# A change to a kernel

A Trainium2 kernel in raw Bass. Each change is traced through the code before it is run; then its result is given, and at the end why.

## The inputs

From the reference program:

~~~python
D_MODEL = 1024
BATCH = 1
SEQ = 512
DEPTH = 1
MIX_WIDTH = D_MODEL
GLA_HEADS = 4
GLA_DV = MIX_WIDTH // 2 // GLA_HEADS
GLA_DK = GLA_DV // 2
GLA_GATE_RANK = 16
GLA_GATE_NORM = 16.0
GLA_CHUNK = 64
SWA_HEAD_DIM = 64
SWA_Q_HEADS = MIX_WIDTH // 2 // SWA_HEAD_DIM
SWA_KV_HEADS = 2
SWA_BLOCK = 128
SWA_WINDOW = 128
REL_BUCKETS = 32
REL_MAX_DIST = 128
D_FF = 4 * D_MODEL
NORM_EPS = 1e-6
COL_SIZES = (
    GLA_HEADS * GLA_DK,
    GLA_HEADS * GLA_DK,
    GLA_HEADS * GLA_DV,
    GLA_HEADS * GLA_DV,
    2 * GLA_GATE_RANK,
    SWA_Q_HEADS * SWA_HEAD_DIM,
    SWA_KV_HEADS * SWA_HEAD_DIM,
    SWA_KV_HEADS * SWA_HEAD_DIM,
)
IN_COLS = int(sum(COL_SIZES))
SPLITS = [int(s) for s in np.cumsum(COL_SIZES)[:-1]]
DEPTH_2 = 2
HEAD_DIM = 64
Q_HEADS = 8
KV_HEADS = 2
GROUP = Q_HEADS // KV_HEADS
ATTN_WIDTH = Q_HEADS * HEAD_DIM
KV_WIDTH = KV_HEADS * HEAD_DIM
WINDOW = 128
BLOCK = 128
POOL_WIDTH = D_MODEL - ATTN_WIDTH
POOL_WINDOWS = (2, 4, 8, 16)
CONV_K = 31
def setup_inputs(seed=0):
    out = dict(first_inputs(seed))
    for name, value in second_inputs(seed + 1).items():
        if name != "x":
            out[name + "_2"] = value
    return out
def setup_inputs(seed=0):
    import zlib
    import numpy as np
    out = dict(_drawn_inputs(seed))
    spreads = {}
    factors = {'gla_norm': 2.888,
     'swa_sink': 64.0,
     'norm_mix_post': 2.937,
     'norm_mlp_pre': 10.244,
     'norm_mlp_post': 13.203,
     'a_sinks_2': 24.874,
     'c_dw_b_2': 15.511,
     'c_ln_b_2': 48.02,
     'pre_norm_2': 2.671,
     'post_norm_2': 11.351,
     'b_pool_scale_2': 3.141,
     'c_ln_g_2': 18.327}
    for name, (base, spread) in spreads.items():
        noise = np.random.default_rng([zlib.crc32(name.encode()), seed]).standard_normal(out[name].shape)
        drawn = base * np.exp(spread * noise) if base else spread * noise
        out[name] = __import__('jax').numpy.asarray(drawn.astype(out[name].dtype))
    for name, factor in factors.items():
        out[name] = (out[name] * factor).astype(out[name].dtype)
    return out
~~~

## The kernel

This version passes the check below. Parts that the changes do not touch are left out, as marked.

~~~python
import numpy as np
import concourse.bass as bass
from concourse import mybir
from contextlib import ExitStack
F32 = mybir.dt.float32
F32R = mybir.dt.float32r
I32 = mybir.dt.int32
ALU = mybir.AluOpType
ACT = mybir.ActivationFunctionType
AX = mybir.AxisListType
P = 128
TOK = 512
NBLK = TOK // P
D = 1024
KT = D // P
# ... lines 16 to 23 left out
STEPS = NBLK * 4
# ... lines 25 to 130 left out
class Chain:
    def __init__(self, eng, sem):
        self.eng, self.sem, self.n, self.reg, self.per = eng, sem, 0, None, 0
    def link(self, ins):
        self.n += 1
        ins.then_inc(self.sem, 1)
        self.eng.wait_ge(self.sem, self.n if self.reg is None else self.reg * self.per + self.n)
# ... lines 138 to 142 left out
def block_kernel(nc, a, out):
    ctx = ExitStack()
    with ctx:
        top = [(nc.sbuf_base + 31) // 32 * 32]
        def at(name, shape, offset, dt=F32):
# ... lines 148 to 153 left out
        def sem(name):
            return ctx.enter_context(nc.semaphore(name))
# ... lines 156 to 168 left out
        ident, ones = ident_ones[:, 0:P], ident_ones[:, P:2 * P]
# ... lines 170 to 181 left out
        o1 = m1("o1", [P, KT, TOK])
# ... lines 183 to 192 left out
        sA = arena_alloc(late)
        bias1 = sA("bias1", [P, 8, BAND1])
        qs1 = sA("qs1", [P, 4, TOK])
        k1 = sA("k1", [P, TOK])
        k1x = sA("k1x", [P, TOK])
        v1 = sA("v1", [P, TOK])
        v1_tok = sA("v1_tok", [P, NBLK, P])
# ... lines 200 to 206 stand in the diff
        kint_f = sA("kint_f", [P, 2, TOK])
        eb = sA("eb", [P, TOK])
        gx, gl, bb = sq[:, 0, :], sq[:, 1, :], sq_sum
        gA = arena_alloc(late)
        S = gA("S", [P, 2, 2, NCH, P])
# ... lines 212 to 223 left out
        o2 = eA("o2", [P, KT, TOK])
# ... lines 225 to 233 left out
        oq2 = eA("oq2", [P, 4, P])
# ... lines 235 to 276 left out
        ps6 = ctx.enter_context(nc.psum_tensor("ps6", [P, 512], F32))
        ps7 = ctx.enter_context(nc.psum_tensor("ps7", [P, 512], F32))
        psTf = psT[:, :, :].rearrange("p a b -> p (a b)")
        def xsum(t):
            return (psT[:, 0, :], psT[:, 1, :], ps6[:, :])[t % 3]
# ... lines 282 to 318 left out
        qk_done = sem("qk_done")
        logits_done = sem("logits_done")
        negmax_done = sem("negmax_done")
        exp_done = sem("exp_done")
# ... lines 323 to 328 stand in the diff
        vaT_done = sem("vaT_done")
        vatok_done = sem("vatok_done")
        gate_ps = sem("gate_ps")
        gx_done = sem("gx_done")
# ... lines 333 to 361 left out
        gated_oq = sem("gated_oq")
# ... lines 363 to 408 left out
        block = ctx.enter_context(nc.Block())
        def qdec(d, t):
            return (qdec_f, qa)[d][:, t, :]
        def kint(d, t):
# ... lines 413 to 423 stand in the diff
        def first_steps(c):
            return [("pair", c), ("evacuate", c, 0), ("evacuate", c, 1), ("split", c + 2),
                    ("evacuate", c + 1, 0), ("evacuate", c + 1, 1), ("split", c + 3),
                    ("tile", c + 2, 0), ("tile", c + 2, 1)]
        def mixer1_steps():
            steps = first_steps(0)
            steps += [("keys_values", 0), ("split", 4), ("tile", 3, 1)]
            k = 0
            for c in (4, 5, 6, 7, 8):
                for m, half in enumerate(half_tiles(c)[:2 if c == 8 else 4]):
                    work = [half]
                    if m == 0 and c < 9:
                        work.insert(0, ("split_hi", c + 1))
                    if m == 1 and c < 9:
                        work.insert(0, ("split_lo", c + 1))
                    if c in (6, 7) and m % 2:
                        work.append(("gla_values", 2 * (c - 6) + m // 2))
                    if k >= 8 and k % 3 == 2:
# ... lines 442 to 448 stand in the diff
                      ("gla_A", 0), rest[3], ("gla_A", 1), ("gla_out", 0), rest[4],
                      ("gla_A", 2), ("gla_out", 1), ("gla_sum", 0), rest[5],
                      ("gla_A", 3), ("gla_out", 2), ("gla_sum", 1), ("attention_halves", 0),
                      ("gla_out", 3), ("gla_sum", 2)]
            return steps
        def mixer2_steps():
            steps = [("wtile", N_KV, 0), ("wsplit", N_Q, 0), ("wtile", N_KV, 1), ("wsplit", N_Q, 1),
# ... lines 456 to 459 left out
            for k in range(STEPS + 2):
                work = [halves_left[k]] if k < len(halves_left) else []
                if k in splits:
                    work.insert(0, ("wsplit",) + splits[k])
                if k in (1, 3, 5, 7):
# ... lines 465 to 480 stand in the diff
        def mixer_tile(c, j):
            e = 2 * c + j if c < 3 else (6 if c == 3 else 2 * c - 1 + j)
            return e, 2 + j if c == 1 else (0 if c == 3 else j)
        @block.sync
        def _(sp):
            def wait_slot(c):
                if isinstance(c, int) and c < 2:
                    return
                sp.wait_ge(lo_done, c - 1)
            def load(slot, w, n0, rows0=0, width=CW):
                rows = w[rows0:rows0 + D, :].rearrange("(k p) n -> p k n", p=P)
                for kk in (slice(0, KT // 2), slice(KT // 2, KT)):
                    sp.dma_start(raw[:, slot, kk, 0:width], rows[:, kk, bass.ds(n0, width)])\
                      .then_inc(raw_ready[slot], 16)
            w_in, w_out, w_up, w_down = a["w_in"][0], a["w_out"][0], a["w_up"][0], a["w_down"][0]
            for c, n0 in enumerate((QS, QS + CW, KS, ZA, QA, KA, VA, VA + CW, GA, GA + CW)):
                wait_slot(c)
                load(c % 2, w_in, n0, 0, P if n0 == ZA else CW)
                if c == 0:
                    for b in range(NBLK):
                        sp.dma_start(x_tok[:, b, :], a["x"][0, b * P:(b + 1) * P, :]).then_inc(x_in[b], 16)
            c_in, a_in = a["c_w_in_2"][0], a["a_w_in_2"][0]
            def load_chunk(n, w, parts, rows0=0):
                slot = n % 2
                if n == N_O0:
                    sp.wait_ge(lo_done, C_END)
                elif n == N_O1:
                    sp.wait_ge(tile_done[1], C_END)
                else:
                    sp.wait_ge(wtile_done, CHUNK_END[n - 2])
                rows = w[rows0:rows0 + D, :].rearrange("(k p) n -> p k n", p=P)
                for piece in ((1, 0) if n == N_O0 else (0, 1)):
                    kk = slice(4 * piece, 4 * piece + 4)
                    for at_, n0, width in parts:
                        sp.dma_start(wl[slot][:, kk, at_:at_ + width], rows[:, kk, n0:n0 + width])\
                          .then_inc(wraw[slot][piece], 16)
            def gain(dst, vector, arrived):
                sp.dma_start(dst, bass.AP(vector.tensor, vector.offset, [[0, P], [1, D]])).then_inc(arrived, 16)
            load_chunk(N_O0, w_out, ((0, 0, 512),))
            load_chunk(N_O1, w_out, ((0, 512, 512),))
            sp.wait_ge(og_done, 4)
            sp.wait_ge(Am_done, 8)
            gain(gpost[:, :], a["norm_mix_post"][0], gain_in)
            gain(gpre[:, :], a["norm_mlp_pre"][0], gain_in)
            sp.wait_ge(act_lo_done, 16)
            for b in range(NBLK):
                sp.dma_start(rt[:, b, :], a["x"][0, b * P:(b + 1) * P, :]).then_inc(x2_in[b], 16)
            for q in range(4):
                for j in range(2):
                    load_chunk(up_chunk(q, j), w_up, ((0, D * q + 512 * j, 512),))
                if q == 1:
                    sp.wait_ge(un_done, NBLK)
# ... lines 533 to 538 left out
            sp.wait_ge(uT_done, 2 * 2 * NBLK)
            sp.dma_start(sink2[:, :], bass.AP(a["a_sinks_2"].tensor, 0, [[0, P], [1, 8]])).then_inc(mix2_in, 16)
            sp.dma_start(bias2[:, :, :], a["alibi"]).then_inc(mix2_in, 16)
            sp.dma_start(pw[:, :, :], a["b_pool_w_2"][0].rearrange("g c d -> c g d")).then_inc(mix2_in, 16)
            sp.dma_start(wcnt[:, :, :], a["shapes"][:, 4 * P + TOK:4 * P + TOK + 64]
                         .rearrange("p (g n) -> p g n", g=4)).then_inc(mix2_in, 16)
            load_chunk(N_Q, a_in, ((0, AQ, 512),))
# ... lines 546 to 552 stand in the diff
            sp.wait_ge(ob_done, 4)
            gain(gpost4[:, :], a["post_norm_2"][1], gain4_in)
            conv_w = a["c_dw_w_2"]
            sp.dma_start(tap_rows[:, :], conv_w[0, :, 0, :]).then_inc(taps_in, 16)
            for m in range(PASSES):
                sp.dma_start(tap_sets[32 * m:32 * m + 32, :].rearrange("p (j c) -> p j c", j=4),
                             bass.AP(conv_w.tensor, 4 * m * D, [[32, 32], [D, 4], [1, 32]])).then_inc(taps_in, 16)
            sp.dma_start(pattern[:, :], a["shapes"][:, 4 * P + TOK + 64:4 * P + TOK + 96]).then_inc(taps_in, 16)
            def shift(t):
                sp.wait_ge(evD_done, evacs_before(TILE_AT[N_AB, 0], "D") + t + 1)
                if t >= 2:
                    sp.wait_ge(petap_done, t - 1)
                sp.dma_start(glu_dram[t], glu[:, t % 4, :]).then_inc(glu_out, 16)
                sp.wait_ge(glu_out, 16 * (t + 1))
                for j in range(4):
                    sp.dma_start(shifted[32 * j:32 * j + 32, t % 2, :, :],
# ... lines 569 to 576 left out
            sp.wait_ge(un_done, 3 * NBLK)
# ... lines 578 to 594 left out
            for b in range(NBLK):
                sp.wait_ge(res_done, 3 * NBLK + b + 1)
                sp.dma_start(out[0, b * P:(b + 1) * P, :], rt[:, b, :]).then_inc(out_done, 16)
            sp.wait_ge(out_done, 16 * NBLK)
        @block.tensor
        def _(pe):
# ... lines 601 to 631 left out
            for b in range(NBLK):
# ... lines 633 to 641 left out
                if b == 0:
                    pe.wait_ge(vec_in, 16)
                    pe.transpose(ps7[:, 0:V_N], vec_rows[:, :], ident[0:V_N, 0:V_N]).then_inc(vec_ps, 1)
            pe.wait_ge(rel_in, 2 * 16)
            pe.wait_ge(gatew_set, 1)
            pe.matmul(ps6[0:8, :], relw[:, :], hot[:, :], start=True, stop=True).then_inc(relf_ps, 1)
            def token_sums(n):
# ... lines 649 to 651 left out
                pe.matmul(ps7[:, :], ones[:, :], sq[:, 1, :], start=False, stop=True).then_inc(rsum_done, 1)
# ... lines 653 to 705 left out
            def turn_block(s, b):
                pe.wait_ge(un_done, NBLK * s + b + 1)
                for g in range(2):
# ... lines 709 to 712 left out
                    for k in range(4 * g, 4 * g + 4):
                        last = pe.transpose(psT[:, g, (k % 4) * P:(k % 4 + 1) * P], un[:, b % 2, k * P:(k + 1) * P],
                                            ident[:, :])
                    last.then_inc(uT_done, 1)
            def turn_conv(t):
# ... lines 718 to 720 left out
                for b in range(NBLK):
                    last = pe.transpose(ps7[:, b * P:(b + 1) * P], ct[:, t % 2, b * P:(b + 1) * P], ident[:, :])
# ... lines 723 to 755 left out
            def turn_hidden(b):
# ... lines 757 to 759 left out
                dst = (ps6, ps7)[b % 2]
                for k in range(4):
                    last = pe.transpose(dst[:, k * P:(k + 1) * P], zq[:, b % 2, k * P:(k + 1) * P], ident[:, :])
                last.then_inc(hT_ps, 1)
            def gla_sum(h):
# ... lines 765 to 774 stand in the diff
                pvs, keys = 16 * layer + before(layer, at, "pv"), before(layer, at, "gla_keys")
                if pvs:
                    pe.wait_ge(oq_done, pvs)
# ... lines 778 to 786 stand in the diff
                    pe.wait_ge(vatok_done, values)
                if gates:
                    pe.wait_ge(gx_done, gates)
            def mixer_step_pe(layer, step, at):
# ... lines 791 to 800 left out
                elif what == "keys_values":
# ... lines 802 to 806 left out
                    for b in range(NBLK):
                        last = pe.transpose(ps7[:, b * P:(b + 1) * P], VT[layer][:, b * P:(b + 1) * P], ident[:, :])
                    last.then_inc(vT_done, 1)
                elif what == "qk":
                    n, hp, k = i // 4, i % 4, 16 * layer + i
                    kbs, _ = window(layer, n)
# ... lines 813 to 818 left out
                    for j in range(2):
                        keys = KH[layer] if hp // 2 == j else KX[layer]
                        h64 = slice(64 * j, 64 * j + 64)
                        last = pe.matmul(acc[:, 2 + j, 0:len(kbs) * P], QH[layer][h64, hp, n * P:(n + 1) * P],
                                         keys[h64, kbs[0] * P:(kbs[-1] + 1) * P], start=True, stop=True)
                    last.then_inc(qk_done, 1)
                elif what == "transpose":
                    n, k = i // 4, 16 * layer + i
                    kbs, _ = window(layer, n)
# ... lines 828 to 830 left out
                    for b in range(len(kbs)):
                        for j in range(2):
                            last = pe.transpose(psTf[:, (2 * b + j) * P:(2 * b + j + 1) * P],
                                                LG[layer][:, i % 2, j, 1 + b * P:1 + (b + 1) * P], ident[:, :])
                    last.then_inc(pT_done, 1)
                elif what == "pv":
                    n, hp, k = i // 4, i % 4, 16 * layer + i
                    g = hp // 2
                    kbs, _ = window(layer, n)
                    pe.wait_ge(pTs_done, k + 1)
                    if i == 0:
                        pe.wait_ge(vtok_done, layer + 1)
# ... lines 843 to 863 stand in the diff
                    ps7_free(layer, at)
                    for b in range(NBLK):
                        last = pe.transpose(ps7[:, b * P:(b + 1) * P], vaf[:, i % 2, b * P:(b + 1) * P], ident[:, :])
                    last.then_inc(vaT_done, 1)
                elif what == "gla_gate":
# ... lines 869 to 872 left out
                    ps7_free(layer, at)
                    pe.matmul(ps7[:, :], gate_w[:, d, t * P:(t + 1) * P], zz[:, :], start=True, stop=True)\
                      .then_inc(gate_ps, 1)
                elif what == "gla_keys":
                    pe.wait_ge(ks_done, i + 1)
                    ps6_free(layer, at)
                    for b in range(NBLK):
                        last = pe.transpose(ps6[:, b * P:(b + 1) * P], bb[:, b * P:(b + 1) * P], ident[:, :])
                    last.then_inc(kT_done, 1)
                elif what == "gla_dS":
                    pe.wait_ge(kst_done, 4)
                    pe.wait_ge(vatok_done, 4)
                    pe.wait_ge(pTs_done, STEPS)
                    pe.wait_ge(logits_done, STEPS)
# ... lines 887 to 929 left out
                            last = pe.matmul(psT[:, bank, nn], S[h64, t, d, n, :], qdec(d, t)[h64, nn],
                                             start=False, stop=n == NCH - 1)
                    last.then_inc(og_done, 1)
                elif what == "gla_sum":
# ... lines 934 to 940 stand in the diff
                        dst = (ps6[:, :], ps7[:, :], psT[:, 0, :], psT[:, 1, :])[g]
                        pe.matmul(dst, pw[:, g, :], uu[:, g, UPAD:], start=True, stop=True).then_inc(yb_ps, 1)
            for at, step in enumerate(STEPS_OF[0]):
                mixer_step_pe(0, step, at)
# ... lines 945 to 995 left out
            for at, step in enumerate(STEPS_OF[1]):
                mixer_step_pe(1, step, at)
            pe.wait_ge(logits_done, 2 * STEPS)
# ... lines 999 to 1014 left out
            for k in range(KT):
                pe.transpose(ps6[:, k * TAPS:(k + 1) * TAPS], tap_rows[:, k * P:(k + 1) * P], ident[0:TAPS, 0:TAPS])
            pe.transpose(ps6[:, KT * TAPS:KT * TAPS + 32 * PASSES], tap_sets[:, :],
                         ident[0:32 * PASSES, 0:32 * PASSES]).then_inc(taps_ps, 1)
# ... lines 1019 to 1054 left out
        def _(pool):
            chain = Chain(pool, pool_step)
# ... lines 1057 to 1077 left out
            def mixer_step_pool(layer, step):
                what, i = step[0], step[1]
                k = 16 * layer + i
                if what == "gla_scaled":
# ... lines 1082 to 1084 left out
                    if d == 0:
                        pool.wait_ge(enb_done, i + 1)
                        pool.tensor_tensor(kint(d, t), ka[:, t, :], gx[:, :], ALU.mult).then_inc(kint_done, 1)
                    pool.wait_ge(ek_done, i + 1)
                    pool.tensor_tensor(bb[:, :], ka[:, t, :], gl[:, :], ALU.mult).then_inc(ks_done, 1)
                    if d == 1:
                        pool.wait_ge(ks_done, i + 1)
                        pool.tensor_tensor(kint(d, t), ka[:, t, :], gx[:, :], ALU.mult).then_inc(kint_done, 1)
                elif what == "gla_dS" and i == 0:
                    pool.wait_ge(vtok_done, 1)
                    pool.wait_ge(pv_done, STEPS)
# ... lines 1096 to 1123 left out
            for t in range(KT):
                if t >= 2:
                    pool.wait_ge(petap_done, t - 1)
                pool.tensor_tensor(tapw[:, t % 2, :, :].rearrange("p (m c) n -> p m c n", m=PASSES),
                                   pattern.rearrange("p (m c n) -> p m c n", m=1, c=1).to_broadcast([P, PASSES, 4, 32]),
                                   ptaps[:, :, 4 * t:4 * t + 4].rearrange("p m (c n) -> p m c n", n=1)
                                   .to_broadcast([P, PASSES, 4, 32]), ALU.mult).then_inc(tapw_done, 1)
# ... lines 1131 to 1137 left out
        def _(act):
            chain = Chain(act, act_step)
# ... lines 1140 to 1146 left out
            def split(c):
# ... lines 1148 to 1155 left out
                if isinstance(c, int) and c == 3:
                    act.activation(w_hi[:, slot, :, 0:P], raw[:, slot, :, 0:P], ACT.Copy).then_inc(hi_done, 1)
                else:
                    act.activation(w_hi[:, slot, :, :], raw[:, slot, :, :], ACT.Copy).then_inc(hi_done, 1)
# ... lines 1160 to 1177 left out
            def halves(tensor, order, wait):
                for k in order:
                    wait(act, k)
                    act.activation(act_hi[:, k, :], tensor[:, k, :], ACT.Copy).then_inc(act_hi_done, 1)
            def hi(n, piece):
                slot, kk, cols = n % 2, slice(4 * piece, 4 * piece + 4), slice(0, chunk_width(n))
                act.wait_ge(wraw[slot][piece], 16 * sum(chunk_dmas(q) for q in range(slot, n + 1, 2)))
                act.activation(wh[slot][:, kk, cols], wl[slot][:, kk, cols], ACT.Copy).then_inc(whi_done, 1)
# ... lines 1186 to 1198 left out
            def post_scale(s, b):
                act.wait_ge(half_sq, 8 * s + 4 + b + 1)
                act.wait_ge(half_bias, s + 1)
                chain.link(act.activation(ssq[:, s, 12 + b:13 + b], ssq[:, s, 4 + b:5 + b], ACT.Ln,
# ... lines 1203 to 1205 left out
            def pre_scale(s, b):
# ... lines 1207 to 1210 left out
                chain.link(act.activation(ssq[:, s, 20 + b:21 + b], ssq[:, s, 16 + b:17 + b], ACT.Ln,
# ... lines 1212 to 1214 left out
            def hi_turned(s, b):
                for g in range(2):
                    act.wait_ge(uT_done, 2 * (NBLK * s + b) + g + 1)
                    act.activation(act_hi[:, 4 * g:4 * g + 4, b * P:(b + 1) * P],
                                   psT[:, g, :].rearrange("p (k n) -> p k n", k=4), ACT.Copy).then_inc(hiT_done, 1)
# ... lines 1220 to 1233 left out
            def mixer_step_act(layer, step):
# ... lines 1235 to 1240 left out
                elif what == "keys_values":
# ... lines 1242 to 1245 left out
                    act.activation(KX[layer][64:128, :], KH[layer][0:64, :], ACT.Copy).then_inc(kx_done, 1)
                    act.activation(KX[layer][0:64, :], KH[layer][64:128, :], ACT.Copy).then_inc(kx_done, 1)
                    act.wait_ge(vT_done, layer + 1)
                    act.activation(VTOK[layer][:, :, :], ps7[:, :].rearrange("p (b n) -> p b n", b=NBLK), ACT.Copy)\
# ... lines 1250 to 1256 left out
                                       accum_out=SM[layer][:, i % 2, j, 2:3]).then_inc(exp_done, 1)
                elif what == "transpose":
                    w = len(window(layer, i // 4)[0]) * 2 * P
                    act.wait_ge(pT_done, k + 1)
                    if k >= 1:
# ... lines 1262 to 1271 stand in the diff
                                   ACT.Copy).then_inc(vatok_done, 1)
                elif what == "gla_gate":
                    d, t = i % 2, i // 2
                    act.wait_ge(gx_done, i + 1)
                    if i >= 1:
                        act.wait_ge(ks_done, i)
                    chain.link(act.activation(gl[:, :], gx[:, :], ACT.Abs))
                    chain.link(act.activation(gl[:, :], gl[:, :], ACT.Exp, scale=-1.0))
# ... lines 1280 to 1289 left out
                elif what == "gla_keys":
                    act.wait_ge(kT_done, i + 1)
                    act.activation(kst(i % 2, i // 2), ps6[:, :].rearrange("p (b n) -> p b n", b=NBLK), ACT.Copy)\
                       .then_inc(kst_done, 1)
                elif what == "gla_out":
                    act.wait_ge(og_done, i + 1)
                    act.activation(o1[:, i, :], psT[:, i % 2, :], ACT.Copy).then_inc(og_out, 1)
                    act.wait_ge(og_out, i + 1)
                    if i >= 2:
                        act.wait_ge(ogsum_done, i - 1)
                    act.activation(sq[:, i % 2, :], o1[:, i, :], ACT.Square).then_inc(ogsq_done, 1)
                elif what == "gla_sum":
# ... lines 1302 to 1313 stand in the diff
                    exp_ln_tables()
                    halves(o2, (4, 5, 6, 7), lambda e, k: e.wait_ge(ob_done, k - 3))
            def head_scale(h):
                rr = (bb, eb)[h % 2]
# ... lines 1318 to 1320 left out
                chain.link(act.activation(rr[:, :], (ps6, ps7)[h % 2][:, :], ACT.Ln, bias=eps[:, 0:1], scale=1.0 / P))
# ... lines 1322 to 1324 left out
            act.activation(vec[:, :], ps7[:, 0:V_N], ACT.Copy).then_inc(vec_done, 1)
# ... lines 1326 to 1328 left out
            act.activation(relF[:, :], ps6[0:8, :], ACT.Copy).then_inc(relf_sb, 1)
            act.wait_ge(relf_sb, 1)
            act.dma_start(relF_dram, relF[:, :].rearrange("h (r n) -> h r n", r=1).to_broadcast([8, REPEAT, TOK]))\
# ... lines 1332 to 1350 left out
            halves(o1, (0, 1, 2, 3), lambda e, k: e.wait_ge(og_gated, k + 1))
# ... lines 1352 to 1357 left out
            def hidden(e, m, dst):
                act.wait_ge(wtile_done, e + 1)
                act.activation(zr[:, m % 2, :], acc[:, TILES[e][2], :], ACT.Relu).then_inc(zr_done, 1)
                if dst is not None:
                    act.wait_ge(evD_done, evacs_before(e, "D") + 1)
                    act.activation(dst, zq[:, m % 2, :], ACT.Copy).then_inc(hhi_done, 1)
            def hi_hidden_turned(b):
                act.wait_ge(hT_ps, b + 1)
                act.activation(hid_hi[:, 0:4, b * P:(b + 1) * P],
                               (ps6, ps7)[b % 2][:, :].rearrange("p (k n) -> p k n", k=4), ACT.Copy).then_inc(hhi_done, 1)
# ... lines 1368 to 1418 left out
            def conv_out(t):
                act.wait_ge(convT_ps, t + 1)
                act.activation(convT[:, :, t * P:(t + 1) * P], ps7[:, :].rearrange("p (b n) -> p b n", b=NBLK),
                               ACT.Copy).then_inc(convT_done, 1)
# ... lines 1423 to 1428 left out
            act.activation(taps_all[:, :], ps6[:, 0:KT * TAPS + 32 * PASSES], ACT.Copy).then_inc(taps_done, 1)
# ... lines 1430 to 1489 left out
        def _(dve):
            chain = Chain(dve, dve_step)
# ... lines 1492 to 1498 left out
            def evac_scaled(c, j, bank, dst, rows=P):
                dve.wait_ge(tile_done[j], c + 1)
                dve.tensor_tensor(dst, acc[0:rows, bank, :], R[0:rows, :], ALU.mult).then_inc(evac_done, 1)
# ... lines 1502 to 1539 left out
            def half_gained(s, c, b):
# ... lines 1541 to 1544 left out
                if s == 1:
                    dve.tensor_tensor(yg[:, b, half], yg[:, b, half], gains[:, half], ALU.mult).then_inc(gain_step, 1)
# ... lines 1547 to 1552 left out
            def new_resid(s, b):
# ... lines 1554 to 1560 left out
                dve.scalar_tensor_tensor(out=rt[:, b, :], in0=yg[:, b, :], scalar=ssq[:, s, 12 + b:13 + b],
                                         in1=rt[:, b, :], op0=ALU.mult, op1=ALU.add).then_inc(res_done, 1)
            def normed(s, b):
# ... lines 1564 to 1567 left out
                dve.scalar_tensor_tensor(out=un[:, b % 2, :], in0=rt[:, b, :], scalar=ssq[:, s, 20 + b:21 + b],
                                         in1=gpre[:, :], op0=ALU.mult, op1=ALU.mult).then_inc(un_done, 1)
# ... lines 1570 to 1602 left out
            def mixer_step_dve(layer, step):
# ... lines 1604 to 1620 left out
                elif what == "softmax":
                    n, hp = i // 4, i % 4
                    kbs, b0 = window(layer, n)
                    w = len(kbs) * P
                    lg, sm = LG[layer][:, i % 2, :, :], SM[layer][:, i % 2, :, :]
# ... lines 1626 to 1633 left out
                    dve.tensor_copy(lg[:, :, 0], SINK[layer][:, 2 * hp:2 * hp + 2]).then_inc(sink_set, 1)
                    dve.scalar_tensor_tensor(out=lg[:, :, 1:1 + w], in0=acc[:, 2:4, 0:w], scalar=QSCALE,
                                             in1=BIAS[layer][:, 2 * hp:2 * hp + 2, b0:b0 + w],
                                             op0=ALU.mult, op1=ALU.add).then_inc(logits_done, 1)
                    dve.wait_ge(logits_done, k + 1)
                    dve.wait_ge(sink_set, k + 1)
                    chain.link(dve.tensor_reduce(sm[:, :, 0], lg[:, :, 0:1 + w], AX.X, ALU.max))
                    dve.tensor_scalar(sm[:, :, 1], sm[:, :, 0], -1.0, None, ALU.mult).then_inc(negmax_done, 1)
# ... lines 1642 to 1654 stand in the diff
                        dve.tensor_tensor(oq2[:, :, :], oq2[:, :, :],
                                          ga2[:, i // 4, :].rearrange("p (h n) -> p h n", h=4), ALU.mult)\
                           .then_inc(gated_oq, 1)
                elif what == "gla_gate":
                    d, t = i % 2, i // 2
# ... lines 1660 to 1663 left out
                    dve.tensor_scalar(gx[:, :], ps7[:, :], bias, None, ALU.add).then_inc(gx_done, 1)
                elif what == "gla_decay":
# ... lines 1666 to 1668 left out
                    chain.link(dve.scalar_tensor_tensor(out=gx[:, :], in0=gx[:, :], scalar=0.0, in1=gl[:, :],
# ... lines 1670 to 1674 left out
                    dve.tensor_tensor_scan(bb[:, rev], restart[:, :], gx[:, rev], 0.0, ALU.mult, ALU.add)\
# ... lines 1676 to 1679 left out
                    dve.tensor_tensor(gl[:, :].rearrange("p (n c) -> p n c", c=GLA_C),
                                      b3[:, :, end:end + 1].to_broadcast([P, NCH, GLA_C]), b3, ALU.subtract)\
                       .then_inc(dk_done, 1)
                elif what == "gla_scaled":
# ... lines 1684 to 1690 left out
                    dve.scalar_tensor_tensor(out=qdec(d, t), in0=qa[:, t, :], scalar=QSCALE, in1=eb[:, :],
                                             op0=ALU.mult, op1=ALU.mult).then_inc(qdec_done, 1)
                elif what == "gla_dS":
# ... lines 1694 to 1696 left out
                    for m in range(NCH - 1):
                        for d in range(2):
# ... lines 1699 to 1703 left out
                            else:
                                dve.wait_ge(S_done, count - 1)
                                ins = dve.scalar_tensor_tensor(out=S[:, i, d, to, :], in0=S[:, i, d, n, :],
                                                               scalar=decay[:, d, i, n:n + 1], in1=src,
                                                               op0=ALU.mult, op1=ALU.add)
                            ins.then_inc(S_done, 1)
                            count += 1
                elif what == "gla_A":
                    for d in range(2):
# ... lines 1713 to 1717 left out
                        mask = masks[:, d:d + 1, :].bitcast(I32).to_broadcast([P, NBLK, P])
# ... lines 1719 to 1722 left out
                elif what == "attention_halves":
                    lower_halves(o1, (4, 5), 1, 0)
                    lo(N_O0, 0)
                    lower_halves(o1, (6, 7), 1, 2)
                elif what == "pooled":
                    dve.wait_ge(wsum_done, i + 1)
                    dve.scalar_tensor_tensor(out=uu[:, i, UPAD:], in0=wsum[:, i % 2, UPAD:], scalar=1.0 / POOLW[i],
                                             in1=uu[:, i, UPAD:], op0=ALU.mult, op1=ALU.subtract)\
                       .then_inc(pooled_done, 1)
                elif what == "pool_out":
                    lower_halves(o2, (0, 1, 2, 3), 2, 0)
                    for g in range(4):
# ... lines 1735 to 1737 left out
                        dve.scalar_tensor_tensor(out=o2[:, 4 + g, :], in0=src, scalar=vec[:, V_PSC + g:V_PSC + g + 1],
                                                 in1=gb2[:, g, :], op0=ALU.mult, op1=ALU.mult).then_inc(ob_done, 1)
# ... lines 1740 to 1742 left out
            def gla_normed(h):
                dve.wait_ge(rr_done, h + 1)
                dve.tensor_tensor(o1[:, h, :], o1[:, h, :], (bb, eb)[h % 2][:, :], ALU.mult).then_inc(on_done, 1)
# ... lines 1746 to 1760 left out
            for h in range(4):
# ... lines 1762 to 1764 left out
                dve.scalar_tensor_tensor(out=o1[:, h, :], in0=o1[:, h, :], scalar=vec[:, V_GN:V_GN + 1],
                                         in1=ga[:, h, :], op0=ALU.mult, op1=ALU.mult).then_inc(og_gated, 1)
# ... lines 1767 to 1775 left out
            def squared(e, m):
                dve.wait_ge(zr_done, ups_before(e) + 1)
                dve.scalar_tensor_tensor(out=zq[:, m % 2, :], in0=acc[:, TILES[e][2], :], scalar=0.0,
                                         in1=zr[:, m % 2, :], op0=ALU.max, op1=ALU.mult).then_inc(evD_done, 1)
# ... lines 1780 to 1841 left out
            def y_tap(t, i):
# ... lines 1843 to 1849 left out
                else:
                    dve.wait_ge(y_step, Y_TAPS * t + i)
                    ins = dve.scalar_tensor_tensor(out=sums, in0=src, scalar=scale, in1=sums, op0=ALU.mult, op1=ALU.add)
                ins.then_inc(y_step, 1)
            def x_tap(t, i):
# ... lines 1855 to 1859 left out
                dve.scalar_tensor_tensor(out=xsum(t), in0=glu[:, t % 4, j:j + TOK], scalar=taps[:, t, j:j + 1],
                                         in1=xsum(t), op0=ALU.mult, op1=ALU.add).then_inc(x_step, 1)
# ... lines 1862 to 1895 left out
            def centred(b):
# ... lines 1897 to 1899 left out
                dve.scalar_tensor_tensor(out=convT[:, b, :], in0=convT[:, b, :], scalar=bnm[:, b, 0:1],
                                         in1=lng[:, :], op0=ALU.subtract, op1=ALU.mult).then_inc(cen_done, 1)
            def scaled(b):
# ... lines 1903 to 1907 left out
                dve.scalar_tensor_tensor(out=un[:, b % 2, :], in0=convT[:, b, :], scalar=rst[:, b:b + 1],
                                         in1=lnb[:, :], op0=ALU.mult, op1=ALU.add).then_inc(cn_done, 1)
            def product_gated(b):
                dve.wait_ge(csilu_done, b + 1)
                dve.wait_ge(evA_done, evacs_before(TILE_AT[N_GZ, b], "A") + 1)
                dve.tensor_tensor(un[:, b % 2, :], un[:, b % 2, :], gate[:, b, :], ALU.mult).then_inc(un_done, 1)
# ... lines 1914 to 1944 left out
    given.update(shapes=shape_constants(), onehot=t5_bucket_onehot(), alibi=alibi_band(),
                 vectors=vector_rows(given))
# ... lines 1947 to 1954 left out
~~~

## The check

Each version is built for the chip and then run in the instruction-level simulator with its race detector on. The run must end, and the outputs must be finite and agree with the reference within bounds. A version can fail by a data race, a semaphore race, a deadlock, NaN or inf, wrong values, a read of memory that it has not written, or a refusal by the build. The simulator fills memory that was never written with NaN and refuses most reads of bytes that still belong to an earlier tile. The race detector takes semaphore waits and drains, with what follows from them, as order. Queue order serves between TensorE's matmuls and transposes, except in the row-tile case below; on another engine it does not order a compute instruction's write after an earlier compute instruction's read, whatever the distance. It also counts as data races, when nothing orders them, two engines on one PSUM bank and 32-partition quadrant, reads included; two matmuls from different row tiles of one tiling mode into one bank and quadrant; and two Pool instructions in which different Q7 cores both read or both write the same 16 partitions, the cores being counted from each operand's start partition. A wait on an engine's compute instruction covers its earlier compute instructions. Most reads of SBUF or PSUM bytes last written under another tensor's name are refused, padding included.

## Change 1, to the kernel above

~~~diff
--- before.py
+++ after.py
@@ -200,7 +200,8 @@
         lg1 = sA("lg1", [P, 2, 2, LGW])
         pT1 = sA("pT1", [P, 3 * 2 * P])
         sm1 = sA("sm1", [P, 2, 2, 4])
-        oq1 = sA("oq1", [P, 4, P])
+        rden = sA("rden", [P, 2, P])
+        rdenT = sA("rdenT", [P, 2, P])
         sink1 = sA("sink1", [P, 8])
         vaf = sA("vaf", [P, 2, TOK])
         qdec_f = sA("qdec_f", [P, 2, TOK])
@@ -323,6 +324,9 @@
         pT_done = sem("pT_done")
         pTs_done = sem("pTs_done")
         pv_done = sem("pv_done")
+        rden_done = sem("rden_done")
+        rdT_ps = sem("rdT_ps")
+        rdT_done = sem("rdT_done")
         oq_done = sem("oq_done")
         oT_done = sem("oT_done")
         o_done = sem("o_done")
@@ -413,11 +417,11 @@
             return (kint_f, ka)[d][:, t, :]
         def kst(d, t):
             return o1[:, 2 * t + d, :].rearrange("p (b n) -> p b n", b=NBLK)
-        def attention_unit(k, work):
+        def attention_unit(k, work, layer):
             steps = [("qk", k)] if k < STEPS else []
             steps += [("transpose", k - 1)] if 1 <= k <= STEPS else []
             steps += [("softmax", k)] if k < STEPS else []
-            steps += [("turn", (k - 2) // 4)] if k >= 5 and k % 4 == 1 else []
+            steps += [("turn", (k - 2) // 4)] if layer == 1 and k >= 5 and k % 4 == 1 else []
             return steps + work + ([("pv", k - 1)] if 1 <= k <= STEPS else [])
         def half_tiles(c):
             return [("tile", c, j, h) for j in range(2) for h in range(2)]
@@ -442,7 +446,7 @@
                         work.insert(0, ("gla_keys", (k - 8) // 3))
                     if 4 <= k <= 15:
                         work.append((("gla_gate", "gla_decay", "gla_scaled")[(k - 4) % 3], (k - 4) // 3))
-                    steps += attention_unit(k, work)
+                    steps += attention_unit(k, work, 0)
                     k += 1
             rest = half_tiles(8)[2:] + half_tiles(9)
             steps += [("gla_dS", 0), rest[0], rest[1], ("wsplit", N_O0, 1), ("gla_dS", 1), rest[2],
@@ -465,16 +469,13 @@
                     work.append(("pool_window", k // 2))
                 if k in (3, 5, 8, 11):
                     work.insert(0, ("pooled", (3, 5, 8, 11).index(k)))
-                steps += attention_unit(k, work)
+                steps += attention_unit(k, work, 1)
             return steps + [("pool_out", 0)]
         def window(layer, n):
             kbs = [b for b in (range(n - 1, n + 2) if layer == 0 else range(n - 1, n + 1)) if 0 <= b < NBLK]
             return kbs, (kbs[0] - (n - 1)) * P
         LG, PT, SM, SINK, BIAS = (lg1, lg2), (pT1, pT2), (sm1, sm2), (sink1, sink2), (bias1, bias2)
-        OQ = (oq1, oq2)
         QH, KH, KX, VT, VTOK, OO = (qs1, q2), (k1, k2), (k1x, k2x), (v1, v2), (v1_tok, v2_tok), (o1, o2)
-        def o_tile(layer, hp):
-            return (4 if layer == 0 else 0) + hp
         STEPS_OF = (mixer1_steps(), mixer2_steps())
         def before(layer, at, what):
             return sum(step[0] == what for step in STEPS_OF[layer][:at])
@@ -546,7 +547,7 @@
             load_chunk(N_U, a_in, ((0, AU, 512),))
             load_chunk(N_GB, a_in, ((0, AGB, 512),))
             load_chunk(N_AO0, a["ab_w_out_2"][0], ((0, 0, 512),))
-            sp.wait_ge(o_done, 8)
+            sp.wait_ge(o_done, 4)
             gain(gpost[:, :], a["post_norm_2"][0], gain_in)
             gain(gpre[:, :], a["pre_norm_2"][1], gain_in)
             load_chunk(N_AO1, a["ab_w_out_2"][0], ((0, 512, 512),))
@@ -765,10 +766,10 @@
                 pe.wait_ge(ogsq_done, h + 1)
                 if h >= 2:
                     pe.wait_ge(rr_done, h - 1)
-                elif h == 0:
+                else:
                     pe.wait_ge(kst_done, 4)
-                else:
-                    pe.wait_ge(o_done, 4)
+                    pe.wait_ge(vatok_done, 4)
+                    pe.wait_ge(oq_done, STEPS)
                 pe.matmul((ps6, ps7)[h % 2][:, :], ones[:, :], sq[:, h % 2, :], start=True, stop=True)\
                   .then_inc(ogsum_done, 1)
             def ps6_free(layer, at):
@@ -778,9 +779,11 @@
                 if keys:
                     pe.wait_ge(kst_done, keys)
             def ps7_free(layer, at):
-                turns, values = 4 * layer + before(layer, at, "turn"), before(layer, at, "gla_values")
+                turns, values = before(layer, at, "turn"), before(layer, at, "gla_values")
                 gates = before(layer, at, "gla_gate")
                 pe.wait_ge(vtok_done, layer + 1)
+                if layer == 0 and before(0, at, "pv"):
+                    pe.wait_ge(rdT_done, before(0, at, "pv"))
                 if turns:
                     pe.wait_ge(o_done, turns)
                 if values:
@@ -843,21 +846,28 @@
                     ps6_free(layer, at)
                     if k == 0:
                         pe.wait_ge(relf_sb, 1)
-                    for j in range(2):
+                    if layer == 0:
+                        pe.wait_ge(rden_done, k + 1)
+                        ps7_free(layer, at)
+                        pe.transpose(ps7[:, 0:P], rden[:, i % 2, :], ident[:, :]).then_inc(rdT_ps, 1)
                         for b, kb in enumerate(kbs):
-                            last = pe.matmul(ps6[:, 64 * j:64 * j + 64],
-                                             PT[layer][:, (2 * b + j) * P:(2 * b + j + 1) * P],
-                                             VTOK[layer][:, kb, 64 * g:64 * g + 64],
-                                             start=b == 0, stop=b == len(kbs) - 1)
+                            for j in range(2):
+                                last = pe.matmul(ps6[64 * j:64 * j + 64, 0:P], VTOK[layer][:, kb, 64 * g:64 * g + 64],
+                                                 PT[layer][:, (2 * b + j) * P:(2 * b + j + 1) * P],
+                                                 start=b == 0, stop=b == len(kbs) - 1)
+                    else:
+                        for j in range(2):
+                            for b, kb in enumerate(kbs):
+                                last = pe.matmul(ps6[:, 64 * j:64 * j + 64],
+                                                 PT[layer][:, (2 * b + j) * P:(2 * b + j + 1) * P],
+                                                 VTOK[layer][:, kb, 64 * g:64 * g + 64],
+                                                 start=b == 0, stop=b == len(kbs) - 1)
                     last.then_inc(pv_done, 1)
                 elif what == "turn":
-                    if layer == 0:
-                        pe.wait_ge(oq_done, 4 * (i + 1))
-                    else:
-                        pe.wait_ge(gated_oq, i + 1)
+                    pe.wait_ge(gated_oq, i + 1)
                     ps7_free(layer, at)
                     for hp in range(4):
-                        last = pe.transpose(ps7[:, hp * P:(hp + 1) * P], OQ[layer][:, hp, :], ident[:, :])
+                        last = pe.transpose(ps7[:, hp * P:(hp + 1) * P], oq2[:, hp, :], ident[:, :])
                     last.then_inc(oT_done, 1)
                 elif what == "gla_values":
                     pe.wait_ge(evac_done, mixer_tile(6 + i // 2, i % 2)[0] + 1)
@@ -934,7 +944,7 @@
                     gla_sum(i)
                 elif what == "pool_out":
                     pe.wait_ge(mix2_in, 16 * MIX2_LOADS)
-                    pe.wait_ge(o_done, 8)
+                    pe.wait_ge(o_done, 4)
                     pe.wait_ge(vtok_done, 2)
                     for g in range(4):
                         pe.wait_ge(pooled_done, g + 1)
@@ -1262,10 +1272,14 @@
                         act.wait_ge(pv_done, k)
                     act.activation(PT[layer][:, 0:w], psTf[:, 0:w], ACT.Copy).then_inc(pTs_done, 1)
                 elif what == "turn":
-                    o0 = o_tile(layer, 0)
-                    act.wait_ge(oT_done, 4 * layer + i + 1)
-                    act.activation(OO[layer][:, o0:o0 + 4, i * P:(i + 1) * P],
+                    act.wait_ge(oT_done, i + 1)
+                    act.activation(o2[:, 0:4, i * P:(i + 1) * P],
                                    ps7[:, :].rearrange("p (h n) -> p h n", h=4), ACT.Copy).then_inc(o_done, 1)
+                elif what == "pv" and layer == 0:
+                    act.wait_ge(rdT_ps, k + 1)
+                    if k >= 2:
+                        act.wait_ge(oq_done, k - 1)
+                    act.activation(rdenT[:, i % 2, :], ps7[:, 0:P], ACT.Copy).then_inc(rdT_done, 1)
                 elif what == "gla_values":
                     act.wait_ge(vaT_done, i + 1)
                     act.activation(va_tok[:, :, i * P:(i + 1) * P], ps7[:, :].rearrange("p (b n) -> p b n", b=NBLK),
@@ -1302,12 +1316,12 @@
                     head_scale(i)
                 elif what == "attention_halves":
                     act.wait_ge(evac_done, E_END)
-                    halves(o1, (4, 5), lambda e, k: e.wait_ge(o_done, 4))
+                    halves(o1, (4, 5), lambda e, k: e.wait_ge(oq_done, STEPS))
                     hi(N_O0, 0)
-                    halves(o1, (6, 7), lambda e, k: e.wait_ge(o_done, 4))
+                    halves(o1, (6, 7), lambda e, k: e.wait_ge(oq_done, STEPS))
                 elif what == "pool_out":
                     act.wait_ge(wtile_done, CHUNK_END[N_GB])
-                    halves(o2, (0, 1, 2, 3), lambda e, k: e.wait_ge(o_done, 8))
+                    halves(o2, (0, 1, 2, 3), lambda e, k: e.wait_ge(o_done, 4))
                     for h in range(4):
                         act.wait_ge(evD_done, evacs_before(TILE_AT[N_GB, h], "D") + 1)
                         act.activation(gb2[:, h, :], gb2[:, h, :], ACT.Silu).then_inc(silu2_done, 1)
@@ -1642,13 +1656,23 @@
                 elif what == "pv":
                     dve.wait_ge(exp_done, 2 * (k + 1))
                     sm = SM[layer][:, i % 2, :, :]
-                    chain.link(dve.reciprocal(sm[:, :, 3:4], sm[:, :, 2:3]))
-                    dve.wait_ge(pv_done, k + 1)
-                    if i % 4 == 0 and k >= 4:
-                        dve.wait_ge(oT_done, k // 4)
-                    dve.tensor_tensor(OQ[layer][:, i % 4, :].rearrange("p (j d) -> p j d", j=2),
-                                      ps6[:, 0:P].rearrange("p (j d) -> p j d", j=2),
-                                      sm[:, :, 3:4].to_broadcast([P, 2, 64]), ALU.mult).then_inc(oq_done, 1)
+                    if layer == 0:
+                        if k >= 2:
+                            dve.wait_ge(pv_done, k - 1)
+                        dve.reciprocal(rden[:, i % 2, :].rearrange("p (j d) -> p j d", j=2),
+                                       sm[:, :, 2:3].to_broadcast([P, 2, 64])).then_inc(rden_done, 1)
+                        dve.wait_ge(pv_done, k + 1)
+                        dve.wait_ge(rdT_done, k + 1)
+                        dve.tensor_tensor(o1[:, 4 + i % 4, (i // 4) * P:(i // 4 + 1) * P], ps6[:, 0:P], rdenT[:, i % 2, :],
+                                          ALU.mult).then_inc(oq_done, 1)
+                    else:
+                        chain.link(dve.reciprocal(sm[:, :, 3:4], sm[:, :, 2:3]))
+                        dve.wait_ge(pv_done, k + 1)
+                        if i % 4 == 0 and i >= 4:
+                            dve.wait_ge(oT_done, i // 4)
+                        dve.tensor_tensor(oq2[:, i % 4, :].rearrange("p (j d) -> p j d", j=2),
+                                          ps6[:, 0:P].rearrange("p (j d) -> p j d", j=2),
+                                          sm[:, :, 3:4].to_broadcast([P, 2, 64]), ALU.mult).then_inc(oq_done, 1)
                     if layer == 1 and i % 4 == 3:
                         dve.wait_ge(oq_done, k + 1)
                         dve.wait_ge(evA_done, evacs_before(TILE_AT[N_GA, i // 4], "A") + 1)
~~~

### Trace

1. The hunks in order.
- Arena `sA`: `oq1` [P,4,P] goes; `rden`, `rdenT` [P,2,P] come in.
- New semaphores `rden_done`, `rdT_ps`, `rdT_done`.
- `attention_unit` takes `layer`; "turn" steps exist only for layer 1. Both callers pass the layer.
- `OQ` and `o_tile` are removed.
- SP: `o_done` 8 becomes 4.
- `gla_sum`: h=0,1 wait `kst_done` 4, `vatok_done` 4, `oq_done` 16.
- `ps7_free`: turns lose `4 * layer`; layer 0 waits `rdT_done`.
- PE "pv", layer 0: transpose of `rden` into `ps7[:, 0:P]`, matmuls with swapped operands into `ps6[64j:64j+64, 0:P]`. "turn" reads `oq2` only.
- PE "pool_out": `o_done` 4.
- ACT: "turn" waits `oT_done` i+1; new "pv" copy of ps7 into `rdenT`; the halves wait `oq_done` 16 and `o_done` 4.
- DVE "pv", layer 0: reciprocal into `rden`, product into `o1[:, 4+hp, block n]`; layer 1 waits `oT_done` i//4.

2. Space. `oq1` was 4·128·4 = 2048 bytes per partition; `rden` and `rdenT` are 1024 each. Later offsets do not move. Both are written before their first read: `rden` slot i%2 by the DVE reciprocal, `rdenT` slot i%2 by the ACT copy.

3. Values and PSUM groups. `PT[:, (2b+j)P...]` holds keys on partitions and queries on columns. `matmul(out, VTOK[:, kb, 64g:64g+64], PT)` gives [64 d, 128 queries] on partitions 64j to 64j+63. `rden[q, 64j+d]` = 1/sum(q,j); transposed it is `rdenT[64j+d, q]`. That equals what the old transpose of `oq1[:, hp, :]` put in `o1[:, 4+hp, nP:(n+1)P]`. Do the two interleaved groups in ps6 clear each other's bits? j=0 writes quadrants 0-1, j=1 quadrants 2-3. The Trainium skill, "PSUM — Partial Sum Buffer", states that a first matmul clears only the quadrants it writes and that groups in different quadrants are independent. All contract over 128 partitions, so only column tiles differ. The sums hold.

4. Step order in layer 0. The loop runs c=4..7 with four halves and c=8 with two: k=0..17. Unit k is qk k, transpose k-1, softmax k, work, pv k-1. So pv 0 is in unit 1 and pv 15 in unit 16. `gla_values` 0..3 fall at k=9, 11, 13, 15; `gla_gate` 0..3 at k=4, 7, 10, 13; `gla_keys` 0..3 at k=8, 11, 14, 17. `kst(d,t)` uses `o1` tiles 2t+d, 0..3, disjoint from tiles 4..7 that DVE now writes.

5. ps7 ownership. pv k on PE calls `ps7_free` before its transpose.
- pv 0: `vtok_done` 1 covers ACT's read for `VTOK`; no `rdT_done` wait since none precedes.
- pv 3 (unit 4, after gate 0): `rdT_done` 3, `gx_done` 1.
- pv 15: `rdT_done` 15, `vatok_done` 4, `gx_done` 4.
Gates and values call `ps7_free` too, so gate 0 waits `rdT_done` 3 and values 0 (unit 9) waits 8. DVE's read of ps7 for gate i follows `gate_ps`, which follows ACT's last `rdenT` copy; ACT's next copy follows `rdT_ps`, which follows `gx_done`. No two engines meet in the bank.
After pv 15: `gla_sum(1)` writes ps7 behind `oq_done` 16, which DVE raises after `rdT_done` 16. The `gla_dS` waits (`pTs_done`, `logits_done` 16) do not name `rdT_done`; its body, lines 887-929, is left out. The old code had turn 3 in unit 17 using ps7 with no `o_done` wait printed there either, and `gla_sum(1)` was the step that waited for it. No printed line shows an earlier ps7 write.

6. ps6. `ps6_free` at pv k waits `oq_done` k, DVE's product of step k-1. DVE reads `ps6[:, 0:P]` after `pv_done` k+1. `gla_keys` 3 in unit 17 waits `oq_done` 16, and `gla_sum(0)` waits `kst_done` 4. Ordered as before.

7. `rden` and `rdenT` slots. DVE rewrites `rden` slot k%2 after `pv_done` k-1 (k=2 waits 1, k=15 waits 14). That increment is on the last matmul of pv k-2, issued after the transpose that read the slot, and a wait on an engine's compute instruction covers its earlier compute instructions. ACT rewrites `rdenT` slot k%2 after `oq_done` k-1, the DVE product that read it. Both slots are closed by those two lines.

8. The removed `chain.link` on the reciprocal. It used to order the read of `sm[:, :, 2:3]` before later DVE work. ACT's next `accum_out` into `SM[:, i%2, j, 2:3]` is softmax k+2. Now DVE waits `pv_done` k+1, which follows PE's `rden_done` k+1 wait, so the reciprocal is complete before DVE issues softmax k+2 and raises `negmax_done`. ACT's waits for the Exp are left out (lines 1250-1256). ACT also passes `rdT_ps` k+1 in pv k, which precedes softmax k+2 in its stream and implies `rden_done` k+1. That printed wait suffices.

9. The removed layer-0 wait `oT_done` guarded `oq1`, which is gone. Who used `o1` tiles 4..7 before the new, earlier write (unit 1 instead of unit 5)? No printed line names them earlier; the allocation behind `m1` is left out. Readers: ACT's `halves` waits `oq_done` 16, which covers all sixteen DVE writes. DVE's `lower_halves` body is left out; `halves` raises `act_hi_done` after that wait.

10. Deadlock? Unit 2 by hand: DVE does softmax 2, work, then pv 1: `exp_done` 4 (softmax 1, unit 1), reciprocal, `rden_done` 2. PE pv 1 needs `pTs_done` 2 (ACT, earlier in unit 2), `oq_done` 1, `rden_done` 2, `rdT_done` 1. ACT pv 1 needs `rdT_ps` 2. DVE then needs `pv_done` 2 and `rdT_done` 2. Every wait points to an earlier step or forward along DVE, PE, ACT, DVE inside the step, so no cycle forms. Unit 16 has the same shape.

11. Counts. `oT_done` and `o_done` now rise only in layer 1: turns at k=5, 9, 13, 17 with index 0..3, total 4. ACT waits 1..4, DVE waits 1, 2, 3 at i=4, 8, 12, `ps7_free` counts 0..3, and SP, PE and ACT wait 4. `oq_done` and `pv_done` still rise once per step to 32. Each new semaphore has one incrementing engine. A leftover use of `o_done` or `OQ` in omitted lines is not visible.

12. Legality. The fp32 transpose is 128×128 into PSUM. The matmul output starts at partition 0 or 64, a valid column tile by the Trainium skill, "TensorE: Matmul & The Clock Gate". The product has one PSUM input and one SBUF input, both from partition 0. The reciprocal reads a stride-0 SBUF view shaped [P,2,64] matching its output. Three more semaphores likely still fit by the printed line ranges.

13. Weighing. No fault follows from the printed lines. The riskiest new access is the per-step transpose into ps7 among gates and values; `pe.wait_ge(rdT_done, before(0, at, "pv"))` with the `vatok_done` and `gx_done` waits closes it. What remains possible is a race or refusal in omitted code. The forecast is a pass.

Verdict before the run: it passes the check (chance of passing: 77 in 100).

### Result

The version passed the check. It also gave the right result on a Trainium2 chip.

## Why change 1 passed

A near version failed with a data race:

~~~text
PsumBankConflict: PSUM bank conflict (core 0): Activation READ(ps6) and the earlier PE WRITE(ps6) both use PSUM bank 6, partitions 0-31, and nothing orders them: the earlier instruction is PE instruction #244 and engine Activation is only synchronized with PE instructions through #241.
Prior Instruction I-681 :  PE Matmult out=[dt.float32@ps6_set:[[512, 64], [1, 128]]] in=[dt.float32@pT1_78_set+256:[[768, 128], [1, 128]], dt.float32@v1_tok_76_set+128:[[512, 128], [1, 64]]] start_tensor_calc=False stop_tensor_calc=True tile_size=(128, 64) tile_position=(0, 0) 
[cut]
~~~

From that version to this one:

~~~diff
--- before.py
+++ after.py
@@ -783,4 +783,6 @@
                 gates = before(layer, at, "gla_gate")
                 pe.wait_ge(vtok_done, layer + 1)
+                if layer == 0 and before(0, at, "pv"):
+                    pe.wait_ge(rdT_done, before(0, at, "pv"))
                 if turns:
                     pe.wait_ge(o_done, turns)
@@ -847,5 +849,6 @@
                     if layer == 0:
                         pe.wait_ge(rden_done, k + 1)
-                        pe.transpose(ps6[:, P:2 * P], rden[:, i % 2, :], ident[:, :]).then_inc(rdT_ps, 1)
+                        ps7_free(layer, at)
+                        pe.transpose(ps7[:, 0:P], rden[:, i % 2, :], ident[:, :]).then_inc(rdT_ps, 1)
                         for b, kb in enumerate(kbs):
                             for j in range(2):
@@ -1277,5 +1280,5 @@
                     if k >= 2:
                         act.wait_ge(oq_done, k - 1)
-                    act.activation(rdenT[:, i % 2, :], ps6[:, P:2 * P], ACT.Copy).then_inc(rdT_done, 1)
+                    act.activation(rdenT[:, i % 2, :], ps7[:, 0:P], ACT.Copy).then_inc(rdT_done, 1)
                 elif what == "gla_values":
                     act.wait_ge(vaT_done, i + 1)
~~~

The exposed place is the new transpose of `rden` and ACT's copy of it into `rdenT`. ACT waits for `rdT_ps`, raised by the transpose, but not for this step's `pv_done`, so its copy can overlap the "pv" matmuls that follow on PE into `ps6[64 * j:64 * j + 64, 0:P]`.

The near version put the transpose in `ps6[:, P:2 * P]`: other columns, same bank. Its message names that pair: ACT reads ps6, bank 6, partitions 0-31, synchronized with PE only through #241, the transpose (I-681 reads `pT1` at +256, so b=1, j=0, the third matmul after it), while I-681 (#244), a `stop` matmul over 64 partitions of ps6, is unordered. The rule comes from the Trainium skill, "PSUM — Partial Sum Buffer": two engines on one bank and quadrant collide even at disjoint columns, and colliding reads return wrong data. The message agrees.

This version uses `ps7[:, 0:P]`, so ACT reads ps7 while PE writes ps6. The `ps7_free(layer, at)` call before the transpose holds it behind earlier readers (`vtok_done`, `vatok_done`, `gx_done`). The added `pe.wait_ge(rdT_done, before(0, at, "pv"))` holds the next transpose, gate matmul or value transpose until ACT's copy is done; dropping that wait alone is not run. ps6 keeps PE and DVE apart in "pv": DVE reads after `pv_done` k+1, PE rewrites after `oq_done` k.

The trace in hindsight. Steps 5 and 6 decided it: the ps7 waits recount correctly (3 before gate 0, 8 before values 0, 15 before pv 15). The trace never stated that ACT's copy overlaps the ps6 matmuls and is safe only through the separate bank, the fault the near version shows.

Step 9 holds too: both of its units recount correctly, and no printed line names `o1` tiles 4..7 earlier.

Steps 5 (`gla_dS` body), 8 (the Exp waits), 9 (`m1`, `lower_halves`), 11 and 12 (semaphore total) rested on left-out lines. The pass settles that these hold no detected race, leftover name or refusal.

To carry over. When a new PE result is read from PSUM by ACT or DVE on its own semaphore, check which PE writes follow before that read completes: they must be ordered with the read by a wait or go to another bank or quadrant, since other columns of the same bank collide. If the result moves into a bank with other users, check that every later writer waits for the new reader.
